# A change to a kernel

A Trainium2 kernel in raw Bass. Each change is traced through the code before it is run; then its result is given, and at the end why.

## The inputs

From the reference program:

~~~python
D_MODEL = 1024
BATCH = 1
SEQ = 512
DEPTH = 2
CHUNK = 64
Q_BLOCK = 128
N_MIXERS = 2
N_A = (DEPTH + 1) // 2
N_B = DEPTH // 2
MLA_HEADS = 8
MLA_NOPE = 128
MLA_ROPE = 64
MLA_V = 128
MLA_Q_RANK = 384
MLA_KV_RANK = 256
MLA_IN = MLA_Q_RANK + MLA_KV_RANK + MLA_ROPE
ROPE_THETA = 10000.0
DIFF_HEADS = 8
DIFF_HEAD_DIM = 64
DIFF_V = 2 * DIFF_HEAD_DIM
DIFF_IN = 3 * DIFF_HEADS * 2 * DIFF_HEAD_DIM
D_FF = -(-8 * D_MODEL // (3 * 256)) * 256
ALPHA = (2 * DEPTH) ** 0.25
BETA = (8 * DEPTH) ** -0.25
LN_EPS = 1e-5
RMS_EPS = 1e-6
NEG_BIG = -1e30
N_EVEN = (DEPTH + 1) // 2
N_ODD = DEPTH // 2
D_A = D_MODEL // 2
A_CONV = 3
D_B = D_MODEL // 2
POOL_WINDOWS = (2, 4, 8, 16)
POOL_GROUPS = len(POOL_WINDOWS)
POOL_GC = D_B // POOL_GROUPS
EV_IN = 3 * D_A + D_B
EV_MIX = D_A + D_B
D_C = D_MODEL // 2
HEAD_DIM = 64
H_C = D_C // HEAD_DIM
D_D = D_MODEL // 2
D_CONV = 31
OD_IN = 3 * D_C + H_C + 2 * D_D
OD_MIX = D_C + D_D
D_FF_2 = int(math.ceil((8 * D_MODEL / 3) / 256) * 256)
def setup_inputs(seed=0):
    out = dict(first_inputs(seed))
    for name, value in second_inputs(seed + 1).items():
        if name != "x":
            out[name + "_2"] = value
    return out
def setup_inputs(seed=0):
    import zlib
    import numpy as np
    out = dict(_drawn_inputs(seed))
    spreads = {}
    factors = {'mla_g_q': 8.0,
     'mla_g_kv': 8.0,
     'diff_lam_k1': 8.0,
     'diff_lam_q2': 8.0,
     'diff_g_sub': 23.6,
     'od_forget_b_2': 39.016,
     'od_dw_b_2': 8.0,
     'od_cn_g_2': 6.058,
     'od_cn_b_2': 8.0,
     'ev_pool_scale_2': 3.378}
    for name, (base, spread) in spreads.items():
        noise = np.random.default_rng([zlib.crc32(name.encode()), seed]).standard_normal(out[name].shape)
        drawn = base * np.exp(spread * noise) if base else spread * noise
        out[name] = __import__('jax').numpy.asarray(drawn.astype(out[name].dtype))
    for name, factor in factors.items():
        out[name] = (out[name] * factor).astype(out[name].dtype)
    return out
~~~

## The kernel

This version passes the check below. Parts that the changes do not touch are left out, as marked.

~~~python
import itertools
import math
from contextlib import ExitStack
import concourse.bass as bass
import numpy as np
from concourse import mybir
F32 = mybir.dt.float32
F32R = mybir.dt.float32r
ALU = mybir.AluOpType
ACT = mybir.ActivationFunctionType
P = 128
S = 512
NB = S // P
D = 1024
KD = D // P
D_FF = 2816
HID = (12, 10)
QR, KVR = 384, 256
ROPE, NOPE = 64, 128
RING = 6144
HALF = 512
ALPHA = 4.0 ** 0.25
LN_EPS, RMS_EPS = 1e-5, 1e-6
NEG = -1e30
GLU_BANKS = ((0, 1), (3, 0), (1, 2), (3, 0))
BIG = 3.0e38
MLA_SCALE = (NOPE + ROPE) ** -0.5
# ... lines 28 to 37 left out
for _name, _w in (("g_c", 5), ("g_sub", 1), ("conv_w", 12), ("pool_s", 4),
                  ("dw_w", 4 * TAPS), ("dw_b", 4), ("cn_g", 4), ("cn_b", 4), ("lam", 4), ("f_b", 1)):
# ... lines 40 to 43 left out
for _name, _w in (("ident", P), ("dist", S), ("causal", P), ("invcnt", 64), ("slopes", 8)):
    CCOL[_name] = _n
    _n += _w
NCON = _n
# ... lines 48 to 59 stand in the diff
        if sizes is None:
            down = 0
            for half in range(2):
# ... lines 63 to 70 left out
    for u, (name, i, size) in enumerate(units):
        step = 1536 if size == 1536 else 2048 if size <= 2048 else 3072
        def latest(off):
            return max((v for v, t in enumerate(table) if t[3] < off + size and off < t[3] + t[2]), default=-1)
        off = PLACED.get((name, i))
# ... lines 76 to 80 left out
UNITS = unit_table()
SEMS = 4
# ... lines 83 to 90 stand in the diff
STEPS = [(t, k) for t in range(3) for k in range(KD)]
# ... lines 92 to 99 stand in the diff
    def __init__(self):
        self.n = 0
    def at(self, d=0):
        return self.n + d
    def add(self, k=1):
        self.n += k
def build(nc, x, xT, par, con, rcon, gb, w, out):
    ctx = ExitStack()
    with ctx:
        def sb(name, shape, dt=F32, stack=ctx):
            return stack.enter_context(nc.sbuf_tensor(name, shape, dt))
        def sem(name):
            return ctx.enter_context(nc.semaphore(name))
# ... lines 113 to 125 left out
        raw = sb("raw", [P, RING])
        whi = sb("whi", [P, RING], F32R)
# ... lines 128 to 137 stand in the diff
        XL = sb("XL", [P, KD, S], F32R)
        sq = [sb(f"sq{i}", [P, S]) for i in range(2)]
        shift = sb("shift", [P, S])
        sqt = sb("sqt", [P, S])
        cons = sb("cons", [P, NCON])
        negmax = sb("negmax", [P, 4])
        rowsum = sb("rowsum", [P, 4])
        rinv = sb("rinv", [P, 4])
        relay = sb("relay", [1, 1])
        sb("pad1", [P, PADDING[1]])
        ident = cons[:, CCOL["ident"]:CCOL["ident"] + P]
# ... lines 149 to 152 left out
        ph = ExitStack()
# ... lines 154 to 158 left out
        def attention_buffers(ph, tag, maps, y, pt=1):
            a = {}
            a["L"] = [[sb(f"{tag}L{i}{m}", [P, S], F32, ph) for m in range(maps)] for i in range(2)]
            a["negmax"], a["rowsum"], a["rinv"] = negmax, rowsum, rinv
            a["PT"] = sb(f"{tag}PT", [P, NB, S], F32, ph)
            if y:
# ... lines 165 to 171 stand in the diff
        rt = shift
        early_stack = ExitStack()
        Cf = sb("Cf", [P, 5, S], F32, early_stack)
# ... lines 175 to 177 left out
        early_stack.close()
        mQN = [[sb(f"mQN{i}{m}", [P, S], F32, ph) for m in range(2)] for i in range(2)]
# ... lines 180 to 186 stand in the diff
        dQ = [sb(f"dQ{i}", [P, S], F32, ph) for i in range(2)]
        dK = [sb(f"dK{i}", [P, S], F32, ph) for i in range(2)]
# ... lines 189 to 193 left out
        ph = ExitStack()
# ... lines 195 to 204 left out
        ph = ExitStack()
# ... lines 206 to 220 left out
        bank = [ctx.enter_context(nc.psum_tensor(f"bank{i}", [P, S], F32)) for i in range(8)]
# ... lines 222 to 228 left out
        w_used = sem("w_used")
        tile_done = sem("tile_done")
        tile_free = sem("tile_free")
        gate_done = sem("gate_done")
        aux_done = sem("aux_done")
# ... lines 234 to 239 stand in the diff
        acc_done = sem("acc_done")
# ... lines 241 to 243 left out
        xn_ready = sem("xn_ready")
# ... lines 245 to 247 left out
        norm_in = sem("norm_in")
# ... lines 249 to 251 left out
        latent_lo = sem("latent_lo")
# ... lines 253 to 256 left out
        rope_ready = sem("rope_ready")
# ... lines 258 to 264 left out
        step = sem("step")
# ... lines 266 to 268 left out
        def _(sp):
            chunk = 3 * P
            for k in range(KD):
                sp.dma_start(raw[:, k * chunk:(k + 1) * chunk], w["mla_in"][0, :, k * chunk:(k + 1) * chunk])\
                  .then_inc(first_in[k], 16)
                sp.dma_start(xs[:, k, :], xT[k]).then_inc(first_in[k], 16)
            sp.dma_start(raw[:, 3072:6144], w["mla_in"][1]).then_inc(raw_ready[1], 16)
            sp.dma_start(parm[:], par).then_inc(par_in, 16)
            sp.dma_start(cons[:], con).then_inc(par_in, 16)
            sp.dma_start(rtab[:], rcon).then_inc(par_in, 16)
            def load(u):
                name, i, size, off, overlaps = UNITS[u]
# ... lines 281 to 296 stand in the diff
                    load_norm(norms.n)
                    norms.add()
            for t in range(NB):
                for d in range(2):
                    sp.wait_ge(xn_ready, 8 * 7 + 2 * t + d + 1)
                    sp.dma_start(out[t, :, d * HALF:(d + 1) * HALF], X[:, t, d * HALF:(d + 1) * HALF]).then_inc(stored, 16)
            sp.wait_ge(stored, 16 * 2 * NB)
        @block.scalar
        def _(act):
            unit, tiles, srcs, auxf, gates, small = (Count() for _ in range(6))
# ... lines 307 to 315 left out
            def split_x(dst, src):
                act.wait_ge(src_ready, srcs.at(1))
                act.copy(dst, src).then_inc(act_hi, 1)
                srcs.add()
            def split_at(dst, src, sem_, value):
                act.wait_ge(sem_, value)
                act.copy(dst, src).then_inc(act_hi, 1)
# ... lines 323 to 330 left out
            def ffn(last=False):
                for half in range(2):
                    n = HID[half]
                    for j in range(n):
# ... lines 335 to 342 left out
                        act.wait_ge(tile_free, tiles.at())
                        act.copy(HH[:, j, :], hf[i][:]).then_inc(act_hi, 1)
# ... lines 345 to 353 left out
            unit.add()
            unit.add()
# ... lines 356 to 390 stand in the diff
            layer_norm((4, 5, 6, 7))
# ... lines 392 to 394 left out
            def diff_head(s, first, last):
                def early(ks):
                    act.wait_ge(tile_free, tiles.at())
# ... lines 398 to 515 left out
        def _(pool):
# ... lines 517 to 529 left out
            def split_x(dst, src, hi):
                pool.wait_ge(act_hi, his.at(1))
                pool.tensor_tensor(dst, src, hi.bitcast(F32), ALU.subtract).then_inc(act_lo, 1)
                his.add()
            vars_, norms = Count(), Count()
            def inverse_root():
                vars_.add()
                pool.wait_ge(var_ready, vars_.at())
                pool.tensor_tensor(root[:], st[:, 2 * NB:3 * NB], neg_half[:], ALU.pow).then_inc(root_ready, 1)
# ... lines 539 to 557 left out
            for k in range(KD):
# ... lines 559 to 563 left out
                pool.tensor_tensor(wlo[:, part], raw[:, part], whi[:, part].bitcast(F32), ALU.subtract)\
                    .then_inc(first_lo if k < KD - 1 else lo_ready, 1)
# ... lines 566 to 581 stand in the diff
            split_w(3)
            for h in range(1, 7):
                inverse_root()
# ... lines 585 to 638 left out
            ffn(True)
# ... lines 640 to 646 stand in the diff
                pe.wait_ge(lo_ready, unit.at(1))
                off = UNITS[unit.n][3]
                used_up[0] += retire if unit.n else 0
                unit.add()
                return off
            def release(ins):
                if used_up[0]:
                    ins.then_inc(w_used, used_up[0])
                    used_up[0] = 0
            def claim(b):
                if b in freed:
                    pe.wait_ge(*freed[b])
            def tile_end(ins, b):
                ins.then_inc(tile_done, 1)
                tiles.add()
                freed[b] = (tile_free, tiles.n)
            def product(out, off, xh, xl, start, stop):
                release(pe.matmul(out, whi[:, off:off + P], xh, start=start, stop=False))
                pe.matmul(out, whi[:, off:off + P], xl, start=False, stop=False)
                return pe.matmul(out, wlo[:, off:off + P], xh, start=False, stop=stop)
# ... lines 667 to 694 left out
            def token_product(b, t, off, xh, xl, start, stop):
                rows = slice(t * P, (t + 1) * P)
# ... lines 697 to 703 left out
            def first_steps(off, ks, source, first, depth, b0):
                for k in ks:
                    xh, xl = source(k)
                    pe.wait_ge(act_lo, los.at(k + 1))
                    for t in range(NB):
# ... lines 709 to 715 stand in the diff
                        for t in range(NB):
                            if ks[0] == 0:
                                claim(b0 + t)
# ... lines 719 to 721 left out
                for ks in units[:-2]:
                    off = begin_unit()
                    for t in range(NB):
                        if ks[0] == 0:
# ... lines 726 to 740 stand in the diff
                token_transposes(NB - 1)
                norms.add(2 * NB)
            tb0 = [0]
            def token_transposes(t):
                if norms.n == 14 * NB:
                    return
                for d in range(2):
                    b = tb0[0] + (2 * t + d) % 4
                    pe.wait_ge(xn_ready, norms.at(2 * t + d + 1))
# ... lines 750 to 755 left out
            def attended(k):
                return XH[:, k, :], XL[:, k, :]
            OUT_KS = (range(0, 4), range(4, 8))
            def out_steps(off, ks, source=attended):
                first_steps(off, ks, source, ks[0] // 4 * 4 if ks else 0, KD, 0)
            def out_units(source=attended):
                los.add(KD)
                tb0[0] = 0
                last_units(OUT_KS, source, KD, 4, True)
# ... lines 765 to 778 left out
            def spread_root(b):
                roots.add()
                pe.wait_ge(root_ready, roots.at())
                spread(b, root)
# ... lines 783 to 797 left out
            def mean_squares(b, src, n):
                from_dve()
                column_sums(b, 0, src, n).then_inc(norm_out, 1)
# ... lines 801 to 817 left out
            def aux_end(ins, b):
                ins.then_inc(aux_done, 1)
                aux.add()
                freed[b] = (aux_free, aux.n)
            def transposes(dst_bank, src, n, ready, value):
                pe.wait_ge(ready, value)
                claim(dst_bank)
                for b in range(n):
                    ins = pe.transpose(bank[dst_bank][:, b * P:(b + 1) * P], src[:, b * P:(b + 1) * P], ident)
                aux_end(ins, dst_bank)
# ... lines 828 to 835 left out
            def value_product(A, v, rows, cols, behind):
                pe.wait_ge(aux_free, aux.at(-behind))
                claim(7)
                for kb in range(NB):
                    ins = pe.matmul(bank[7][rows, kb * P:S], v[:, kb, cols], A["PT"][:, kb, kb * P:S],
                                    start=kb == 0, stop=kb == NB - 1)
                aux_end(ins, 7)
# ... lines 843 to 855 left out
            pe.matmul(bank[4][:, 0:2], ones[:], lam[:, 0:2], start=True, stop=True).then_inc(small_pe, 1)
# ... lines 857 to 923 stand in the diff
            def head_steps(off, slot):
                steps(off, slot, (KD,) * 3, head_offset, XH, XL, (0, 1, 2))
            def diff_head(i, first, last_one):
                pe.wait_ge(tile_free, tiles.at())
                off = begin_unit()
                for j in range(4):
                    n = (j + 1) * P
                    for m in range(2):
                        half = slice(64 * m, 64 * m + 64)
# ... lines 933 to 1045 left out
            off = begin_unit()
            out_steps(off, OUT_ODD[12])
            out_units()
# ... lines 1049 to 1055 stand in the diff
                dve.wait_ge(step, steps.at())
            def take(op, n=1):
                dve.wait_ge(tile_done, tiles.at(n))
                op().then_inc(tile_free, n)
                tiles.add(n)
            def take_aux(op):
                dve.wait_ge(aux_done, aux.at(1))
                op().then_inc(aux_free, 1)
                aux.add()
            def copy_tile(dst, b):
                take(lambda: dve.tensor_copy(dst, bank[b][:]))
            def from_pe():
                outs.add()
                dve.wait_ge(norm_out, outs.at())
            def get_shift(b):
                return dve.tensor_scalar(shift[:], bank[b][:], -1.0 / P, None, ALU.mult)
            def accumulate(T, j, n):
# ... lines 1073 to 1075 left out
                elif j < n - 1:
# ... lines 1077 to 1082 left out
                    ins = dve.tensor_tensor(sq[1][:], sq[1][:], sqt[:], ALU.add)
# ... lines 1084 to 1116 left out
            def mean_square_root(b, eps):
                from_pe()
                dve.tensor_scalar(st[:, 2 * NB:3 * NB], bank[b][:, 0:NB], eps, None, ALU.add).then_inc(var_ready, 1)
                roots.add()
            def xhalf(t, d):
                return X[:, t, d * HALF:(d + 1) * HALF]
            def add_half(t, d, b, scale):
                x = xhalf(t, d)
                dve.wait_ge(acc_done, accs.at(1))
                if scale == 1.0:
                    ins = dve.tensor_tensor(x, x, bank[b][:], ALU.add)
                else:
                    ins = dve.scalar_tensor_tensor(x, x, scale, bank[b][:], ALU.mult, ALU.add)
# ... lines 1130 to 1139 left out
            def token_norm(b0, tbanks, scale):
# ... lines 1141 to 1144 left out
                for t in range(NB):
# ... lines 1146 to 1159 left out
                    for d in range(2):
                        dve.wait_ge(step, steps.at(d - 1))
                        dve.scalar_tensor_tensor(xhalf(t, d), xhalf(t, d), troot[:, t:t + 1], GB[:, D + d * HALF:D + (d + 1) * HALF],
                                                 ALU.mult, ALU.add).then_inc(xn_ready, 1)
# ... lines 1164 to 1169 left out
            def ffn():
                for half in range(2):
# ... lines 1172 to 1178 stand in the diff
                    if half == 0:
                        for d in range(2):
                            for t in range(NB):
                                add_half(t, d, (4, 0)[d] + t, ALPHA)
# ... lines 1183 to 1188 stand in the diff
                aux.add()
                dve.tensor_tensor_reduce(
                    out=A["L"][i][m][:, 0:n], in0=bank[b][:, 0:n], in1=bias[:, S - n:S], scale=-scale, scalar=BIG,
                    op0=ALU.add, op1=ALU.min, accum_out=A["negmax"][:, col:col + 1]).then_inc(aux_free, 1)
            def normalise(A, i, qb, col):
                n = (qb + 1) * P
                exps.add()
                dve.wait_ge(exp_done, exps.at())
                link(dve.reciprocal(A["rinv"][:, col:col + 1], A["rowsum"][:, col:col + 1]))
                row = A["L"][i][0][:, 0:n]
                dve.tensor_scalar(row, row, A["rinv"][:, col:col + 1], None, ALU.mult).then_inc(p_ready, 1)
            def keep_transposed(A, qb):
                n = (qb + 1) * P
                take_aux(lambda: dve.tensor_copy(A["PT"][:, 0:qb + 1, qb * P:n],
                                                 bank[6][:, 0:n].rearrange("p (k q) -> p k q", q=P)))
            def keep_values(dst, b=6):
                take_aux(lambda: dve.tensor_copy(dst[:].rearrange("p k d -> p (k d)"), bank[b][:]))
            for k in range(KD):
                dve.wait_ge(first_in[k], 32)
                link(dve.tensor_copy(XH[:, k, :], xs[:, k, :]))
                dve.tensor_tensor(XL[:, k, :], xs[:, k, :], XH[:, k, :].bitcast(F32), ALU.subtract).then_inc(x_split, 1)
            dve.wait_ge(raw_ready[1], 16)
            link(dve.tensor_copy(whi[:, 3072:6144], raw[:, 3072:6144]))
            dve.tensor_tensor(wlo[:, 3072:6144], raw[:, 3072:6144], whi[:, 3072:6144].bitcast(F32),
                              ALU.subtract).then_inc(dve_split, 1)
            dve.wait_ge(par_in, 48)
            dve.tensor_tensor(lam[:, 0:2], parm[:, PCOL["lam"]:PCOL["lam"] + 4:2], parm[:, PCOL["lam"] + 1:PCOL["lam"] + 4:2],
# ... lines 1216 to 1304 stand in the diff
            smalls.add()
            dve.wait_ge(small_act, smalls.at())
            link(dve.tensor_tensor(lam[:, 6:7], lam[:, 4:5], lam[:, 5:6], ALU.subtract))
            link(dve.tensor_scalar(lam[:, 7:8], lam[:, 6:7], LAMBDA_INIT, None, ALU.add))
            def scale_head(i, head):
                from_pe()
                out = DF["Y"][:, head, :]
                dve.scalar_tensor_tensor(out, dO[i][:], gsub[:], bank[7][:], ALU.mult, ALU.mult).then_inc(src_ready, 1)
            def diff_head(i, h, first, last_one):
                o = 1 - i
                col = cons[:, CCOL["slopes"] + h:CCOL["slopes"] + h + 1]
# ... lines 1316 to 1346 left out
                link(dve.tensor_scalar(p1, p1, DF["rinv"][:, c + 1:c + 2], lam[:, 7:8], ALU.mult, ALU.mult))
                dve.scalar_tensor_tensor(p0, p0, DF["rinv"][:, c:c + 1], p1, ALU.mult, ALU.subtract).then_inc(p_ready, 1)
# ... lines 1349 to 1502 left out
def host_layout(inp):
# ... lines 1504 to 1506 left out
    def unit(m, size=None):
        u = ktiles(m).reshape(P, -1)
        return u if size is None or u.shape[1] == size else np.pad(u, ((0, 0), (0, size - u.shape[1])))
    def down(m, depths):
        starts = np.cumsum((0,) + depths)
# ... lines 1512 to 1529 stand in the diff
           [(f(inp["ffn_w_in_2"])[i], f(inp["ffn_w_out_2"])[i]) for i in range(2)]
    for i, (gu, wd) in enumerate(ffns):
# ... lines 1532 to 1535 left out
    win = f(inp["diff_w_in"])[0].reshape(KD, P, 3, 8, P)[:, :, vqk].transpose(3, 1, 0, 2, 4)
# ... lines 1537 to 1539 left out
    win = f(inp["ev_w_in_2"])[0].reshape(KD, P, 4, 4, P)
# ... lines 1541 to 1547 left out
    win = f(inp["od_w_in_2"])[0]
# ... lines 1549 to 1553 left out
    cols = lambda a: f(a).reshape(-1, P).T
# ... lines 1555 to 1561 left out
    norms = []
    for tag in ("", "_2"):
        for layer in range(2):
            for kind in ("ln_mix", "ln_ffn"):
                row = np.concatenate([f(inp[f"{kind}_g{tag}"])[layer], f(inp[f"{kind}_b{tag}"])[layer]])
                norms.append(np.broadcast_to(row, (P, 2 * D)))
    return w, par, np.stack(norms)
def constants():
# ... lines 1570 to 1576 left out
    for g, win in enumerate(WINDOWS):
        con[:, CCOL["invcnt"] + 16 * g:CCOL["invcnt"] + 16 * g + 16] = 1.0 / np.minimum(np.arange(16) + 1, win)
    con[:, CCOL["slopes"]:CCOL["slopes"] + 8] = -2.0 ** -np.arange(1, 9) / HD_SCALE
# ... lines 1580 to 1586 stand in the diff
    import concourse.bacc as bacc
    from concourse.bass_utils import run_bass_kernel_spmd
    w, par, gb = host_layout(inputs)
    con, rcon = constants()
# ... lines 1591 to 1600 left out
~~~

## The check

Each version is built for the chip and then run in the instruction-level simulator with its race detector on. The run must end, and the outputs must be finite and agree with the reference within bounds. A version can fail by a data race, a semaphore race, a deadlock, NaN or inf, wrong values, a read of memory that it has not written, or a refusal by the build. The simulator fills memory that was never written with NaN and refuses most reads of bytes that still belong to an earlier tile.

## Change 1, to the kernel above

~~~diff
--- before.py
+++ after.py
@@ -48,12 +48,12 @@
 RCOL = {"cos": 0, "sin": S, "mask": 2 * S}
 OUT = (2048,) * 4
 DOWN = ((4, 4, 4), (2, 4, 4))
-STREAM = [("mla_in", (3072, 3072, 1024)), ("mla_pair", (2560,) * 4), ("mla_o", OUT), ("ffn0", None),
+STREAM = [("mla_in", (3072, 3072)), ("mla_pair", (2176,) * 4), ("mla_o", OUT), ("ffn0", None),
           ("diff_in0", (1536,) * 2), ("diff_in", (3072,) * 7), ("diff_o", OUT), ("ffn1", None),
           ("ev_in", (2048,) * 6), ("ev_pool", (512,)), ("ev_b", (2048,) * 2), ("ev_o", OUT), ("ffn2", None),
           ("od_glu0", (2048,)), ("od_f", (1024,)), ("od_glu", (2048,) * 3), ("od_in", (3072,) * 4), ("od_o", OUT),
           ("ffn3", None)]
-PLACED = {("mla_o", 1): 2048, ("diff_in0", 1): 1536}
+PLACED = {("ffn0_gu", 1): 0, ("diff_in0", 1): 1536}
 def unit_table():
     units = []
     for name, sizes in STREAM:
@@ -83,8 +83,7 @@
 FIRST_UNIT = {}
 for _u, (_name, _i, _size, _off, _over) in enumerate(UNITS):
     FIRST_UNIT.setdefault(_name, _u)
-NORM_LOADS = [FIRST_UNIT[_name] + 5 for _name in ("mla_in", "ffn0_gu", "diff_in0", "ffn1_gu", "ev_in", "ffn2_gu")] +     [FIRST_UNIT["od_o"] + 3, FIRST_UNIT["ffn3_gu"] + 5]
-OUT_MLA = ((0,), (), (1,), (2,), (3,), (), (), (4,), (), (5,), (6, 7))
+NORM_LOADS = [FIRST_UNIT["ffn0_gu"]] + [FIRST_UNIT[_name] + 5 for _name in ("ffn0_gu", "diff_in0", "ffn1_gu", "ev_in", "ffn2_gu")] +     [FIRST_UNIT["od_o"] + 3, FIRST_UNIT["ffn3_gu"] + 5]
 OUT_DIFF = ((), (0,), (1, 2), (3,), (), (4,), (5,), (6,), (7,))
 OUT_ODD = ((), (), (0,), (), (1,), (), (), (), (), (), (2,), (3,), (4, 5, 6, 7))
 LATENTS = 5
@@ -92,8 +91,9 @@
 DIFF_SLOTS = (STEPS[0:5], STEPS[5:10], STEPS[10:15], STEPS[15:19], STEPS[19:22], STEPS[22:24])
 ODD_SLOTS = (STEPS[0:3], STEPS[3:6], STEPS[6:9], STEPS[9:12], STEPS[12:15], [], STEPS[15:18], STEPS[18:20], STEPS[20:22],
              STEPS[22:24])
-MLA_K = (3, 3, 3, 3, 2, 2, 2, 2)
-MLA_SLOTS = tuple([(t, k) for k in range(MLA_K[t])] if t is not None else [] for t in (0, 1, 2, 3, 4, None, 5, 6, 7))
+MLA_K = (2, 2, 2, 2, 3, 3, 3)
+MLA_STEPS = [(t, k) for t in range(7) for k in range(MLA_K[t])]
+MLA_SLOTS = (MLA_STEPS[0:3], MLA_STEPS[3:5], MLA_STEPS[5:8], MLA_STEPS[8:9], MLA_STEPS[9:12], MLA_STEPS[12:13], MLA_STEPS[13:17], [])
 def finished(slot, depth):
     return [t for t, k in slot if k == depth[t] - 1]
 class Count:
@@ -128,10 +128,14 @@
         wlo = sb("wlo", [P, RING], F32R)
         idle = ExitStack()
         CL = sb("CL", [P, 5, S], F32R, idle)
+        mVT = [sb(f"mVT{m}", [P, S], F32, idle) for m in range(2)]
         idle.close()
         X = sb("X", [P, NB, D])
         idle = ExitStack()
         ftap = [sb(f"ftap{i}", [P, S], F32, idle) for i in range(4)]
+        idle.close()
+        idle = ExitStack()
+        mPT1 = sb("mPT1", [P, NB, S], F32, idle)
         idle.close()
         GB = sb("GB", [P, 2 * D])
         XH = sb("XH", [P, KD, S], F32R)
@@ -165,7 +169,8 @@
                 a["Y"] = sb(f"{tag}Y", [P, KD, S], F32, ph)
             return a
         ph = ExitStack()
-        ML = attention_buffers(ph, "m", 1, False)
+        mL = [[sb(f"mL{i}{m}", [P, S], F32, ph) for m in range(2)] for i in range(2)]
+        mPT = [sb("mPT0", [P, NB, S], F32, ph), mPT1]
         rtab = sb("rtab", [P, 3 * S], F32, ph)
         CH = sb("CH", [P, 5, S], F32R, ph)
         KR = sb("KR", [P, S], F32, ph)
@@ -180,7 +185,6 @@
         mKN = [[sb(f"mKN{i}{m}", [P, S], F32, ph) for m in range(2)] for i in range(2)]
         mQR = [sb(f"mQR{i}", [P, S], F32, ph) for i in range(2)]
         mV = [[sb(f"mV{i}{m}", [P, NB, P], F32, ph) for m in range(2)] for i in range(2)]
-        mVT = [sb(f"mVT{m}", [P, S], F32, ph) for m in range(2)]
         ph.close()
         ph = ExitStack()
         DF = attention_buffers(ph, "d", 2, True)
@@ -234,6 +238,14 @@
         aux_free = sem("aux_free")
         exp_done = sem("exp_done")
         p_ready = sem("p_ready")
+        lg_done = sem("lg_done")
+        lg_free = sem("lg_free")
+        tr_done = sem("tr_done")
+        tr_free = sem("tr_free")
+        va_done = sem("va_done")
+        va_free = sem("va_free")
+        rec_ready = sem("rec_ready")
+        oh_ready = sem("oh_ready")
         src_ready = sem("src_ready")
         act_hi = sem("act_hi")
         act_lo = sem("act_lo")
@@ -281,16 +293,15 @@
                 sp.wait_ge(lo_ready, max(overlaps, u - SEMS) + 1)
                 sp.dma_start(raw[:, off:off + size], w[name][i, :, 0:size]).then_inc(raw_ready[u % SEMS], 16)
             def load_norm(norm):
-                if norm:
-                    sp.wait_ge(xn_ready, 8 * norm)
+                sp.wait_ge(*((xn_ready, 8 * norm) if norm else (va_free, 16)))
                 if norm == 6:
                     sp.wait_ge(tap_added, 2 * (TAPS - 1))
                 sp.dma_start(GB[:], gb[norm]).then_inc(gb_in, 16)
             norms = Count()
             for u in range(2, len(UNITS)):
                 load(u)
-                if u == 9:
-                    sp.wait_ge(w_used, 7)
+                if u == FIRST_UNIT["mla_o"] + 2:
+                    sp.wait_ge(w_used, FIRST_UNIT["mla_o"])
                     for t in range(NB):
                         sp.dma_start(X[:, t, :], x[t]).then_inc(x_in, 16)
                 if u in NORM_LOADS:
@@ -356,35 +367,56 @@
             act.wait_ge(small_pe, 1)
             act.activation(lam[:, 4:6], bank[4][:, 0:2], ACT.Exp).then_inc(small_act, 1)
             small.add()
-            split_w(2)
-            for j in range(5):
+            split_w()
+            for j in (3, 4, 0, 1, 2):
                 split_x(CH[:, j, :], Cf[:, j, :])
-            tiles.add(7)
+            tiles.add(6)
             def exp_rows(A, i, m, qb, col):
                 act.wait_ge(aux_free, auxf.at(1))
                 row = A["L"][i][m][:, 0:(qb + 1) * P]
                 act.activation(row, row, ACT.Exp, bias=A["negmax"][:, col:col + 1], scale=-1.0,
                                accum_out=A["rowsum"][:, col:col + 1]).then_inc(exp_done, 1)
                 auxf.add()
+            rows_, trx, vax, scaled = (Count() for _ in range(4))
+            def exp_row(row, negcol, sumcol):
+                rows_.add()
+                act.wait_ge(lg_free, rows_.at())
+                act.activation(row, row, ACT.Exp, bias=negcol, scale=-1.0, accum_out=sumcol).then_inc(exp_done, 1)
+            def scale_row(row, col, ready):
+                act.wait_ge(rec_ready, ready)
+                act.activation(row, row, ACT.Copy, scale=col).then_inc(p_ready, 1)
+            def keep_p(pt, b, qb):
+                n = (qb + 1) * P
+                trx.add()
+                act.wait_ge(tr_done, trx.at())
+                act.copy(pt[:, 0:qb + 1, qb * P:n], bank[b][:, 0:n].rearrange("p (k q) -> p k q", q=P)).then_inc(tr_free, 1)
             split_w()
-            tiles.add(8)
-            auxf.add(2)
-            for p in range(4):
-                for j in range(8):
-                    exp_rows(ML, j % 2, 0, j % 4, j % 2)
-                    if j == 1 or p == 3 and j == 4:
-                        split_w()
-                    if j == 5:
-                        auxf.add()
-                        split_at(XH[:, 2 * p, :], sq[0][:], aux_free, auxf.at())
-                    if j > 0:
-                        auxf.add()
-                auxf.add()
-                if p < 3:
-                    auxf.add(2)
-                    tiles.add(8)
-                auxf.add()
-                split_at(XH[:, 2 * p + 1, :], sq[1][:], aux_free, auxf.at())
+            tiles.add(7)
+            def mla_high(p):
+                for m in range(2):
+                    vax.add()
+                    act.wait_ge(va_done, vax.at())
+                    act.copy(XH[:, 2 * p + m, :], bank[6 + m][:]).then_inc(oh_ready, 1)
+            for s in range(17):
+                p, qb = divmod(s, 4)
+                if s < 16:
+                    for m in range(2):
+                        c = 2 * (s % 2) + m
+                        exp_row(mL[s % 2][m][:, 0:(qb + 1) * P], negmax[:, c:c + 1], rowsum[:, c:c + 1])
+                    for m in range(2):
+                        c = 2 * (s % 2) + m
+                        scale_row(mL[s % 2][m][:, 0:(qb + 1) * P], rinv[:, c:c + 1], s + 1)
+                if qb == 0 and s < 16:
+                    vax.add(2)
+                if qb == 1 and p:
+                    mla_high(p - 1)
+                for m in range(2) if s else ():
+                    keep_p(mPT[m], 6 + m, (s - 1) % 4)
+                if qb == 1 or s == 14:
+                    split_w()
+                if p < 3 and qb == 3:
+                    tiles.add(7)
+            mla_high(3)
             split_w(2)
             layer_norm((0, 1, 2, 3))
             ffn()
@@ -566,16 +598,10 @@
             unit.add()
             whis.add()
             relay_split()
-            split_w()
             inverse_root()
             inverse_root()
             his.add(5)
-            split_w(2)
-            for p in range(4):
-                split_w(2 if p == 3 else 1)
-                for m in range(2):
-                    split_x(XL[:, 2 * p + m, :], sq[m][:], XH[:, 2 * p + m, :])
-            split_w(2)
+            split_w(9)
             layer_norm()
             ffn()
             layer_norm()
@@ -640,7 +666,7 @@
             layer_norm()
         @block.tensor
         def _(pe):
-            unit, tiles, los, aux, accs, norms, ins_, roots, probs = (Count() for _ in range(9))
+            unit, tiles, los, aux, accs, norms, ins_, roots, probs, lgs, trs, vas = (Count() for _ in range(12))
             freed = {}
             used_up = [0]
             def begin_unit(retire=1):
@@ -709,7 +735,40 @@
                         if k == 0:
                             claim(b0 + t)
                         token_product(b0 + t, t, off + (k - first) * HALF, xh, xl, k == 0, k == depth - 1)
-            def last_units(units, source, depth, b0, pair):
+            def out_k(off, place, k, ready, begin=False, end=False):
+                pe.wait_ge(*ready)
+                for t in range(NB):
+                    if begin:
+                        claim(t)
+                    token_product(t, t, off + place * HALF, XH[:, k, :], XL[:, k, :], begin, end)
+            def logit_end(ins, b):
+                ins.then_inc(lg_done, 1)
+                lgs.add()
+                freed[b] = (lg_free, lgs.n)
+            def p_transposes(b, src, n):
+                probs.add()
+                pe.wait_ge(p_ready, probs.at())
+                claim(b)
+                for i in range(n):
+                    ins = pe.transpose(bank[b][:, i * P:(i + 1) * P], src[:, i * P:(i + 1) * P], ident)
+                ins.then_inc(tr_done, 1)
+                trs.add()
+                freed[b] = (tr_free, trs.n)
+            def value_end(ins, b):
+                ins.then_inc(va_done, 1)
+                vas.add()
+                freed[b] = (va_free, vas.n)
+            def v_transposes(b, src, ready):
+                pe.wait_ge(tile_free, ready)
+                claim(b)
+                for i in range(NB):
+                    ins = pe.transpose(bank[b][:, i * P:(i + 1) * P], src[:, i * P:(i + 1) * P], ident)
+                value_end(ins, b)
+            def attend(b, rows, v, cols, pt):
+                for kb in range(NB):
+                    ins = pe.matmul(bank[b][rows, kb * P:S], v[:, kb, cols], pt[:, kb, kb * P:S], start=kb == 0, stop=kb == NB - 1)
+                return ins
+            def last_units(units, source, depth, b0, pair, late=None):
                 if not pair:
                     for ks in units:
                         off = begin_unit()
@@ -726,15 +785,19 @@
                             claim(b0 + t)
                         for k in ks:
                             token_product(b0 + t, t, off + (k - ks[0]) * HALF, *source(k), k == 0, False)
-                offs = [begin_unit()]
+                begun = len(units) > 2
+                offs = [begin_unit(0 if late else 1)]
                 for t in range(NB):
                     for i, ks in enumerate(units[-2:]):
                         if t == 0 and i == 1:
-                            offs.append(begin_unit(0))
-                        if ks[0] == 0:
+                            if late:
+                                late()
+                            offs.append(begin_unit(1 if late else 0))
+                        if i == 0 and not begun:
                             claim(b0 + t)
-                        for k in ks:
-                            token_product(b0 + t, t, offs[i] + (k - ks[0]) * HALF, *source(k), k == 0, k == depth - 1)
+                        for j, k in enumerate(ks):
+                            token_product(b0 + t, t, offs[i] + j * HALF, *source(k), not begun and i == 0 and j == 0,
+                                          i == 1 and j == len(ks) - 1)
                     if t > 0:
                         token_transposes(t - 1)
                 used_up[0] += 1
@@ -857,67 +920,71 @@
             off = begin_unit()
             for t in range(3):
                 tile((3, 0, 1)[t], [off + (k * 3 + t) * P for k in range(KD)])
+                if t == 0:
+                    mean_squares(5, sq[0], KVR)
                 if t == 1:
-                    mean_squares(5, sq[1], QR)
+                    spread_root(7)
+            def mla_offset(t, k):
+                return (k * 4 + t) * P if t < 4 else 8 * P + (k * 3 + t - 4) * P
+            def mla_steps(off, slot):
+                steps(off, slot, MLA_K, mla_offset, CH, CL, (2, 3, 0, 1, 2, 3, 0), (3, 3, 3, 3, 0, 0, 0))
+            off = begin_unit()
+            pe.wait_ge(latent_lo, 2)
+            mla_steps(off, MLA_STEPS[0:5])
+            mean_squares(5, sq[1], QR)
+            mla_steps(off, MLA_STEPS[5:8])
             spread_root(6)
-            mean_squares(5, sq[0], KVR)
-            off = begin_unit()
-            claim(2)
-            for k in range(KD):
-                if k == KD // 2:
-                    spread_root(7)
-                ins = product(bank[2][:], off + k * P, XH[:, k, :], XL[:, k, :], k == 0, k == KD - 1)
-            tile_end(ins, 2)
-            def mla_offset(t, k):
-                return k * 4 * P + t * P if t < 4 else 3 * 4 * P + k * 4 * P + (t - 4) * P
-            def mla_steps(off, slot):
-                steps(off, slot, MLA_K, mla_offset, CH, CL, (0, 1, 2, 3, 0, 1, 2, 3), (0, 0, 0, 0, 3, 3, 3, 3))
-            off = begin_unit()
-            pe.wait_ge(latent_lo, 3)
-            for slot in MLA_SLOTS:
-                if slot == MLA_SLOTS[4]:
-                    pe.wait_ge(latent_lo, 5)
-                mla_steps(off, slot)
-            transposes(7, mVT[0], NB, tile_free, tiles.at(-2))
-            transposes(4, mVT[1], NB, tile_free, tiles.at())
-            for p in range(4):
-                i = p % 2
-                pe.wait_ge(tile_free, tiles.at())
-                pe.wait_ge(rope_ready, p + 2)
-                off = begin_unit()
-                for j in range(8):
-                    m, qb = j // 4, j % 4
-                    b, n = 4 + j % 2, (qb + 1) * P
-                    claim(b)
-                    pe.matmul(bank[b][:, 0:n], mQN[i][m][:, qb * P:n], mKN[i][m][:, 0:n], start=True, stop=False)
+            for k in range(3):
+                pe.wait_ge(latent_lo, 3 + k)
+                mla_steps(off, MLA_STEPS[8 + k:9 + k])
+            mla_steps(off, MLA_STEPS[11:])
+            out_ready = {}
+            def mla_attend(p):
+                for m in range(2):
+                    pe.wait_ge(tr_free, trs.at(m - 1))
+                    claim(6 + m)
+                    value_end(attend(6 + m, slice(0, P), mV[p % 2][m], slice(0, P), mPT[m]), 6 + m)
+                    out_ready[2 * p + m] = (va_free, vas.n)
+            def mla_out(k):
+                out_k(off, k % 4, k, out_ready[k], k == 0, k == KD - 1)
+            for s in range(16):
+                p, qb = divmod(s, 4)
+                i, n = p % 2, (qb + 1) * P
+                if qb == 0:
+                    pe.wait_ge(tile_free, tiles.at())
+                    pe.wait_ge(rope_ready, p + 2)
+                    off = begin_unit()
+                if s == 14:
+                    off = begin_unit()
+                for m in range(2):
+                    claim(4 + m)
+                    pe.matmul(bank[4 + m][:, 0:n], mQN[i][m][:, qb * P:n], mKN[i][m][:, 0:n], start=True, stop=False)
+                for m in range(2):
                     half = slice(64 * m, 64 * m + 64)
-                    aux_end(pe.matmul(bank[b][:, 0:n], mQR[i][half, qb * P:n], KR[half, 0:n], start=False, stop=True), b)
-                    if p < 3:
-                        mla_steps(off, MLA_SLOTS[j])
-                    else:
-                        if j == 7:
-                            off = begin_unit()
-                        out_steps(off, OUT_MLA[j])
-                    if j == 5:
-                        value_product(ML, mV[i][0], slice(0, P), slice(0, P), 1)
-                    if j > 0:
-                        probs.add()
-                        transposes(6, ML["L"][(j - 1) % 2][0], (j - 1) % 4 + 1, p_ready, probs.at())
-                    if j == 7 and p < 3:
-                        transposes(7, mVT[0], NB, tile_free, tiles.at(-1))
+                    logit_end(pe.matmul(bank[4 + m][:, 0:n], mQR[i][half, qb * P:n], KR[half, 0:n], start=False, stop=True), 4 + m)
+                if qb == 0:
+                    for m in range(2):
+                        v_transposes(6 + m, mVT[m], tiles.at())
+                if qb == 1 and p:
+                    mla_attend(p - 1)
                 if p < 3:
-                    mla_steps(off, MLA_SLOTS[8])
+                    mla_steps(off, MLA_SLOTS[2 * qb])
                 else:
-                    out_steps(off, OUT_MLA[8])
-                probs.add()
-                transposes(6, ML["L"][1][0], NB, p_ready, probs.at())
+                    mla_out((0, 2, 4, 5)[qb])
+                for m in range(2) if s else ():
+                    p_transposes(6 + m, mL[(s - 1) % 2][m], (s - 1) % 4 + 1)
                 if p < 3:
-                    transposes(4, mVT[1], NB, tile_free, tiles.at())
-                else:
-                    out_steps(off, OUT_MLA[9])
-                value_product(ML, mV[i][1], slice(0, P), slice(0, P), 1 if p < 3 else 0)
-            out_steps(off, OUT_MLA[-1])
-            out_units()
+                    mla_steps(off, MLA_SLOTS[2 * qb + 1])
+                elif qb < 2:
+                    mla_out((1, 3)[qb])
+            for m in range(2):
+                p_transposes(6 + m, mL[1][m], NB)
+            mla_attend(3)
+            def mla_late():
+                mla_out(6)
+                mla_out(7)
+            tb0[0] = 0
+            last_units(OUT_KS, attended, KD, 4, True, mla_late)
             ffn()
             def head_offset(t, k):
                 return (k * 3 + t) * P
@@ -1049,7 +1116,7 @@
             ffn()
         @block.vector
         def _(dve):
-            tiles, aux, los, steps, exps, gates, outs, roots, smalls, accs, norms = (Count() for _ in range(11))
+            tiles, aux, los, steps, exps, gates, outs, roots, smalls, accs, norms, lgs, vas, recs, ohs = (Count() for _ in range(15))
             def link(ins):
                 ins.then_inc(step, 1)
                 steps.add()
@@ -1172,7 +1239,8 @@
                     for j in range(HID[half]):
                         i = j % 2
                         dve.wait_ge(gate_done, gates.at(1))
-                        dve.wait_ge(act_lo, los.at(-1))
+                        if los.n > 1:
+                            dve.wait_ge(act_lo, los.at(-1))
                         take(lambda: dve.tensor_tensor(hf[i][:], sil[i][:], bank[2 * i + 1][:], ALU.mult), 2)
                         gates.add()
                         los.add()
@@ -1183,6 +1251,24 @@
                         dve.wait_ge(acc_free, accs.at())
                     else:
                         token_norm(0, (4, 5, 6, 7), 1.0)
+            def take_value(op):
+                dve.wait_ge(va_done, vas.at(1))
+                op().then_inc(va_free, 1)
+                vas.add()
+            def low_value(k, b):
+                ohs.add()
+                dve.wait_ge(oh_ready, ohs.at())
+                take_value(lambda: dve.tensor_tensor(XL[:, k, :], bank[b][:], XH[:, k, :].bitcast(F32), ALU.subtract))
+            def row_logits(out, b, n, bias, scale, negcol):
+                dve.wait_ge(lg_done, lgs.at(1))
+                lgs.add()
+                dve.tensor_tensor_reduce(out=out, in0=bank[b][:, 0:n], in1=bias[:, S - n:S], scale=-scale, scalar=BIG,
+                                         op0=ALU.add, op1=ALU.min, accum_out=negcol).then_inc(lg_free, 1)
+            def inverse_sums(c):
+                exps.add(2)
+                dve.wait_ge(exp_done, exps.at())
+                dve.reciprocal(rinv[:, c:c + 2], rowsum[:, c:c + 2]).then_inc(rec_ready, 1)
+                recs.add()
             def logits(A, i, m, qb, col, b, bias, scale):
                 n = (qb + 1) * P
                 dve.wait_ge(aux_done, aux.at(1))
@@ -1216,89 +1302,76 @@
                               ALU.mult).then_inc(small_dve, 1)
             dve.tensor_scalar(gsub[:], pcol("g_sub"), 1.0 - LAMBDA_INIT, None, ALU.mult)
             cosT, sinT, maskT = (rtab[:, RCOL[n]:RCOL[n] + S] for n in ("cos", "sin", "mask"))
-            def latent_squares(js, dst):
-                for j in js:
-                    c = Cf[:, j, :]
-                    ins = dve.tensor_tensor((dst if j == js[0] else sqt)[:], c, c, ALU.mult)
-                    link(ins)
-                    if j > js[0]:
-                        ins = dve.tensor_tensor(dst[:], dst[:], sqt[:], ALU.add)
-                        if j == js[-1]:
-                            ins.then_inc(norm_in, 1)
-                        else:
-                            link(ins)
+            def rope(dst, b):
+                dve.wait_ge(tile_done, tiles.at(1))
+                for q in range(4):
+                    a, o = 32 * q, 32 * (q ^ 1)
+                    dve.tensor_tensor(shift[o:o + 32, :], bank[b][a:a + 32, :], sinT[a:a + 32, :], ALU.mult).then_inc(step, 1)
+                    steps.add()
+                take(lambda: dve.tensor_tensor(dst[:], bank[b][:], cosT, ALU.mult))
+                dve.wait_ge(step, steps.at())
+                dve.wait_ge(tile_free, tiles.at())
+                dve.tensor_tensor(dst[:], dst[:], shift[:], ALU.add).then_inc(rope_ready, 1)
+            def latent_tile(j, b, dst, begin, end):
+                c = Cf[:, j, :]
+                dve.wait_ge(tile_done, tiles.at(1))
+                link(dve.tensor_copy(c, bank[b][:]))
+                take(lambda: dve.tensor_tensor((dst if begin else sqt)[:], c, bank[b][:], ALU.mult))
+                if not begin:
+                    dve.wait_ge(tile_free, tiles.at())
+                    ins = dve.tensor_tensor(dst[:], dst[:], sqt[:], ALU.add)
+                    if end:
+                        ins.then_inc(norm_in, 1)
+                    else:
+                        link(ins)
             def latents(js, b):
                 for j in js:
                     dve.scalar_tensor_tensor(Cf[:, j, :], Cf[:, j, :], pcol("g_c", j), bank[b][:], ALU.mult, ALU.mult)\
                        .then_inc(src_ready, 1)
             def low_latents(js):
                 for j in js:
-                    dve.wait_ge(act_hi, j + 1)
+                    dve.wait_ge(act_hi, (3, 4, 5, 1, 2)[j])
                     dve.tensor_tensor(CL[:, j, :], Cf[:, j, :], CH[:, j, :].bitcast(F32), ALU.subtract).then_inc(latent_lo, 1)
-            for j in range(3):
-                copy_tile(Cf[:, j, :], j)
-            dve.wait_ge(tile_free, tiles.at())
-            latent_squares((0, 1, 2), sq[1])
-            copy_tile(Cf[:, 3, :], 3)
-            copy_tile(Cf[:, 4, :], 0)
+            latent_tile(3, 0, sq[0], True, False)
+            latent_tile(4, 1, sq[0], False, True)
+            rope(KR, 2)
             mean_square_root(5, RMS_EPS)
-            dve.wait_ge(tile_free, tiles.at())
-            latent_squares((3, 4), sq[0])
-            take(lambda: dve.tensor_tensor(KR[:], bank[1][:], cosT, ALU.mult))
-            from_pe()
-            mean_square_root(5, RMS_EPS)
-            latents((0, 1, 2), 6)
             from_pe()
             latents((3, 4), 7)
+            low_latents((3, 4))
+            for j in range(3):
+                latent_tile(j, (3, 0, 1)[j], sq[1], j == 0, j == 2)
+            mean_square_root(5, RMS_EPS)
+            from_pe()
+            latents((0, 1, 2), 6)
             low_latents((0, 1, 2))
-            take(lambda: dve.tensor_tensor(rt[:], bank[2][:], sinT, ALU.mult))
-            low_latents((3, 4))
-            dve.wait_ge(tile_free, tiles.at())
-            dve.tensor_tensor(KR[:], KR[:], rt[:], ALU.add).then_inc(rope_ready, 1)
-            def mla_tile(i, t, ropes):
-                b = t % 4
-                if t < 2:
-                    copy_tile(mQN[i][t][:], b)
-                elif t == 2:
-                    take(lambda: dve.tensor_tensor(mQR[i][:], bank[b][:], cosT, ALU.mult))
-                elif t == 3:
-                    dve.wait_ge(rope_ready, ropes)
-                    take(lambda: dve.tensor_tensor(rt[:], bank[b][:], sinT, ALU.mult))
-                    dve.wait_ge(tile_free, tiles.at())
-                    dve.tensor_tensor(mQR[i][:], mQR[i][:], rt[:], ALU.add).then_inc(rope_ready, 1)
+            ropes = Count()
+            ropes.add()
+            def mla_tile(i, t):
+                b = (2, 3, 0, 1, 2, 3, 0)[t]
+                if t == 4:
+                    dve.wait_ge(rope_ready, ropes.at())
+                    rope(mQR[i], b)
+                    ropes.add()
                 else:
-                    copy_tile((mKN[i][t // 2 - 2] if t % 2 == 0 else mVT[t // 2 - 2])[:], b)
-            for t in range(8):
-                mla_tile(0, t, 1)
-            keep_values(mV[0][0], 7)
-            keep_values(mV[0][1], 4)
-            for p in range(4):
-                i, o = p % 2, (p + 1) % 2
-                for j in range(8):
-                    if j > 0:
-                        normalise(ML, (j - 1) % 2, (j - 1) % 4, (j - 1) % 2)
-                    logits(ML, j % 2, 0, j % 4, j % 2, 4 + j % 2, maskT, MLA_SCALE)
-                    for t in finished(MLA_SLOTS[j], MLA_K) if p < 3 else ():
-                        mla_tile(o, t, p + 2)
-                    if j == 5:
-                        if p:
-                            dve.wait_ge(act_lo, los.at(-1))
-                        take_aux(lambda: dve.tensor_copy(sq[0][:], bank[7][:]))
-                        los.add()
-                    if j > 0:
-                        keep_transposed(ML, (j - 1) % 4)
-                    if j == 7 and p < 3:
-                        keep_values(mV[o][0], 7)
-                normalise(ML, 1, 3, 1)
-                for t in finished(MLA_SLOTS[8], MLA_K) if p < 3 else ():
-                    mla_tile(o, t, p + 2)
-                keep_transposed(ML, 3)
-                if p < 3:
-                    keep_values(mV[o][1], 4)
-                if p:
-                    dve.wait_ge(act_lo, los.at(-1))
-                take_aux(lambda: dve.tensor_copy(sq[1][:], bank[7][:]))
-                los.add()
+                    copy_tile((mKN[i][0], mKN[i][1], mVT[0], mVT[1], None, mQN[i][0], mQN[i][1])[t][:], b)
+            for t in range(7):
+                mla_tile(0, t)
+            for s in range(17):
+                p, qb = divmod(s, 4)
+                i, c = p % 2, 2 * (s % 2)
+                for m in range(2) if s < 16 else ():
+                    n = (qb + 1) * P
+                    row_logits(mL[s % 2][m][:, 0:n], 4 + m, n, maskT, MLA_SCALE, negmax[:, c + m:c + m + 1])
+                for m in range(2) if qb == 0 and p < 4 else ():
+                    take_value(lambda: dve.tensor_copy(mV[i][m][:].rearrange("p k d -> p (k d)"), bank[6 + m][:]))
+                if s < 16:
+                    inverse_sums(c)
+                if qb == 1 and p or s == 16:
+                    for m in range(2):
+                        low_value(2 * (p - 1) + m, 6 + m)
+                for t in finished(MLA_SLOTS[2 * qb] + MLA_SLOTS[2 * qb + 1], MLA_K) if p < 3 else ():
+                    mla_tile((p + 1) % 2, t)
             dve.wait_ge(x_in, 16 * NB)
             out_projection()
             ffn()
@@ -1512,18 +1585,17 @@
         units = [unit(m[a * P:b * P, d * HALF:(d + 1) * HALF], 4 * HALF) for d in range(2) for a, b in zip(starts, starts[1:])]
         return np.stack(units)
     w = {}
-    swap = np.r_[32:64, 0:32]
     win = f(inp["mla_w_in"])[0]
     kr = win[:, 640:704]
-    w["mla_in"] = np.stack([unit(win[:, 0:384]), unit(np.concatenate([win[:, 384:640], kr, kr], 1)),
-                            unit(np.concatenate([kr[:, swap]] * 2, 1), 3072)])
+    w["mla_in"] = np.stack([unit(win[:, 0:384]), unit(np.concatenate([win[:, 384:640], kr, kr], 1))][::-1])
     uq, ukv = f(inp["mla_w_uq"])[0].reshape(QR, 8, 192), f(inp["mla_w_ukv"])[0]
     pairs = []
     for p in range(4):
         a, b = uq[:, 2 * p], uq[:, 2 * p + 1]
         ra, rb = a[:, 128:], b[:, 128:]
-        q = np.concatenate([a[:, :128], b[:, :128], ra, rb, ra[:, swap], rb[:, swap]], 1)
-        pairs.append(np.concatenate([unit(q), unit(ukv[:, 512 * p:512 * p + 512])], 1))
+        q = np.concatenate([ra, rb, a[:, :128], b[:, :128]], 1)
+        kv = ukv[:, 512 * p:512 * p + 512].reshape(KVR, 2, 2, P).transpose(0, 2, 1, 3).reshape(KVR, 512)
+        pairs.append(np.concatenate([unit(kv), unit(q)], 1))
     w["mla_pair"] = np.stack(pairs)
     w["mla_o"] = down(f(inp["mla_w_o"])[0], (4, 4))
     ffns = [(f(inp["ffn_w_gu"])[i], f(inp["ffn_w_down"])[i]) for i in range(2)] + \
@@ -1580,7 +1652,7 @@
     inv = np.float32(10000.0) ** (-np.arange(0, ROPE, 2, dtype=np.float32) / np.float32(ROPE))
     ang = (np.arange(S, dtype=np.float32)[None, :] * inv[:, None].astype(np.float32)).astype(np.float32)
     cos, sin = np.cos(ang), np.sin(ang)
-    rcon = np.concatenate([np.concatenate([cos] * 4), np.concatenate([-sin, sin] * 2),
+    rcon = np.concatenate([np.concatenate([cos] * 4), np.concatenate([sin, -sin] * 2),
                            np.where(hidden, NEG, 0.0)], 1).astype(np.float32)
     return con, rcon
 def kernel(**inputs):
~~~

### Trace

1. Hunks in order.
   - Tables: `mla_in` becomes two units, `mla_pair` 2176 wide, with new `PLACED`, `NORM_LOADS`, `MLA_K`, `MLA_SLOTS`.
   - SBUF: `mVT` joins `CL` under `X`; `mPT1` lies under `GB`, beside `ftap`; `mL`, `mPT` replace `ML`.
   - Semaphores: `lg_*`, `tr_*`, `va_*`, `rec_ready`, `oh_ready` are added.
   - SP: norm 0 waits on `va_free` 16; `X` loads at u == 8 after `w_used` 6.
   - ACT: split order (3, 4, 0, 1, 2), a 17-trip row loop, `keep_p`, `mla_high`.
   - Pool: `split_w()` before the two `inverse_root()` goes; `split_w(9)` comes after them; the XL splits go.
   - PE: helpers, `last_units(late)`, and a rewritten latent and attention stream on banks 0 to 7.
   - DVE: `rope`, `latent_tile`, `low_value`, `row_logits`, `inverse_sums`, and a guard in `ffn`.
   - Host: reversed `mla_in`, regrouped pairs, flipped sine signs.

2. Weight layout. A pair holds kv as 2 k-tiles × 512 = 1024 columns, then q as 3 × 384 = 1152, 2176 in all. `mla_offset` gives `(k * 4 + t) * P` for t < 4 and `8 * P + (k * 3 + t - 4) * P` after; 8P = 1024. The transpose orders kv as k0, k1, v0, v1, which `mla_tile` reads as `mKN[i][0], mKN[i][1], mVT[0], mVT[1]`. `MLA_STEPS` has 2·4 + 3·3 = 17 entries, and the slots cover 0:17. The layout agrees.

3. Rotary signs. Is the half swap right now that the swapped weights are gone? `shift[o:o + 32]` takes `bank[b][a:a + 32] * sinT[a:a + 32]` with o = a ^ 32. Rows 0–31 come from input rows 32–63 with `-sin`, rows 32–63 from rows 0–31 with `sin`. One input is PSUM and one is SBUF, so the Trainium skill's limit of one PSUM tensor input per VectorE instruction holds.

4. Overlays. `CL` (10240 bytes) plus `mVT` (4096) is 14336, inside `X` at 16384. The `X` load waits for `w_used` 6, released by the first product of unit 6, which follows the last `v_transposes` at s = 12. The Trainium skill says matmuls complete in program order, so that read is over. `mPT1` and `GB` are 8192 bytes each; norm 0 waits for `va_free` 16, which is 8 V transposes and 8 attends, so the last `mPT1` read is done.

5. Row loop. At s, `row_logits` writes `mL[s % 2]` after `lg_done`; PE issued the transposes of s-2 in trip s-1, before those logits. At s = 5, `mla_attend(0)` precedes the transposes of row s = 4, so `mPT` is read before rewriting. ACT's `vax` runs 2, 4, then 5 and 6 at s = 5, and ends at 15, 16; PE issues in the same order. `scale_row` rereads what `exp_row` wrote, across `exp_done` and `rec_ready`. `exp_done` and `p_ready` still total 32 each. No fault here.

6. Start of the MLA phase: can Pool, PE and DVE all advance? Pool's printed order is `relay_split()`, `inverse_root()`, `inverse_root()`, `his.add(5)`, `split_w(9)`. `inverse_root` does `vars_.add()` and `pool.wait_ge(var_ready, vars_.at())`, so the second call waits for `var_ready` 2. Pool issues the low split of unit 2 only after that wait.

   `lo_ready` reaches 1 from unit 0's last chunk and 2 from the relay of unit 1. The body of `split_w` is left out, but the counts fix its role: 9 calls cover units 2 to 10, just as 1 + 2 + 5 + 2 covered 2 to 11 before.

7. PE over the same stretch. In unit 1, `tile(3)`, `mean_squares(5, sq[0], KVR)`, `tile(0)`, `spread_root(7)`, `tile(1)`. The first mean needs `norm_in` from `latent_tile(4, 1, sq[0], False, True)`, which arrives. DVE raises `var_ready` to 1, Pool's first root passes, and the spread follows.

   Next comes `off = begin_unit()` for unit 2, whose line is `pe.wait_ge(lo_ready, unit.at(1))`: with unit.n = 2 it waits for 3. Only after it come `mla_steps(off, MLA_STEPS[0:5])` and `mean_squares(5, sq[1], QR)`.

8. DVE. After `low_latents((3, 4))` and three `latent_tile` calls it runs the second `mean_square_root(5, RMS_EPS)`. That begins with `from_pe()`, waiting for the third `norm_out`. The third `norm_out` is PE's `mean_squares(5, sq[1], QR)`. The add that raises `var_ready` follows this wait.

   The circle: PE at unit 2 waits for `lo_ready` 3; Pool gives that after its second root; the root waits for `var_ready` 2; DVE gives that after the third `norm_out`; PE gives that after unit 2 begins.

9. Can anything break the circle? The earlier order put `split_w()` for unit 2 before both roots, and PE ran both `mean_squares` before unit 2 began. This version moves PE's second mean past `begin_unit` and also moves Pool's split behind the second root. ACT's `split_w()` supplies the high half, while PE waits on `lo_ready`. DVE's own split feeds unit 1 through `dve_split`. No printed line adds a third count from elsewhere. Each queue is in order, so Pool cannot take the split early.

10. Remaining places. `low_latents` waits `(3, 4, 5, 1, 2)[j]`, matching ACT's split order. `mla_late` reads `off` as set at s == 14, unit 7, right for k = 6, 7. `begin_unit(0)` then `begin_unit(1)` keeps unit 7 until its last use. `if los.n > 1` first waits for `act_lo` 1 at j = 2, correct now that MLA adds none. These hold.

11. Weighing. The layout, overlays and row loop close on their lines. The circle of steps 6 to 8 occurs on every schedule, before any attention row is computed, and no race or wrong value was found ahead of it. The forecast is that the run stops with Pool at its second `inverse_root`, PE at unit 2's `lo_ready` and DVE at its third `norm_out`: a deadlock.

Verdict before the run: it deadlocks (chance of passing: 4 in 100).

### Result

The version deadlocked.

~~~text
DeadlockException: Deadlock detected!
simulate(): machine quiescent with 31 timeline(s) still parked — deadlock:
  core 0 I-14345: parked on SemWait { wait: SyncWait { sync_type: semaphore, id: 138, ant_name: Some("norm_out"), wait_mode: sem_ge_imm, wait_value: Some(3), wait_reg: None }, receive_overhead_ns: 7 }
  core 0 I-2238: parked on SemWait { wait: SyncWait { sync_type: semaphore, id: 139, ant_name: Some("var_ready"), wait_mode: sem_ge_imm, wait_value: Some(2), wait_reg: None }, receive_overhead_ns: 35 }
[cut]
~~~

## Trying a fix

Steps 6 to 8 found it: the parked waits, `norm_out` 3 (DVE) and `var_ready` 2 (Pool), belong to that circle; PE's `lo_ready` 3 falls in the cut. Pool must split unit 2 before its second root, while the first still serves `spread_root(7)`.

~~~diff
--- before.py
+++ after.py
@@ -600,7 +600,8 @@
             relay_split()
             inverse_root()
+            split_w()
             inverse_root()
             his.add(5)
-            split_w(9)
+            split_w(8)
             layer_norm()
             ffn()
~~~

Unit 2's low half now needs only ACT's high half and the first root, which PE's second `mean_squares` does not gate. `lo_ready` reaches 3, PE issues that mean, and `norm_out` 3, `var_ready` 2 and the second root follow. The calls 1 + 8 keep the total of 9. The main risk is a race or wrong value in the rewritten attention that this stop hid, or a wait in the left-out `split_w` body. Chance of passing: 77 in 100.

The patched version passed the check.

The run confirms that unit 2's low split between the two roots removes the stop, and that the values agree; the patched version was not run on a chip. The patch cures the fault: it keeps all nine Pool splits and takes back no other line of the change. It moves the second root behind one split in Pool's stream. The body of `split_w` stays unprinted, so its own waits are inferred. The printed part of the message does not show PE's wait either: that PE stood at `lo_ready` 3 is read from the code, not from the cut lines.

## Why change 1 failed

The deciding rule comes from the code: each engine takes its waits in stream order, so a split placed behind a wait cannot serve the work that would end that wait.

Before the change two orders each kept the circle open: Pool ran `split_w()` before both roots, and PE issued both means before its third unit. The change gave up both. The patch restores the needed part of the first, unit 2's split ahead of the second root, and that is enough. A chip would hang too (not run), since these waits cannot be met.

The trace in hindsight. The forecast was right, and steps 6 to 8 decided it. Recounted: 9 Pool splits for units 2 to 10, 17 pair steps, 16 `va_free` increments, 32 each of `exp_done` and `p_ready` in the MLA phase, and `w_used` 6 at unit 6; all stand. Step 1 is wrong on one placement that decides nothing: `mPT1` does not lie beside `ftap`; an `idle.close()` stands between them, so the two take the same bytes under `GB`. Step 6 rested on the left-out body of `split_w`, with its role inferred from counts; the pass of the patched version, which only moves one split, agrees with that. The first run stopped before it could test steps 3 to 5 on rotary signs, overlays and the row loop; the patched version keeps those lines and passes in the simulator.

To carry over. When a change moves work behind a wait on any engine, such as a split behind a root or a product behind a `begin_unit`, walk each engine's stream up to the first wait it cannot pass and look for a circle of semaphore values.
